# A change to a kernel

A Trainium2 kernel in Tile. Each change is traced through the code before it is run; then its result is given, and at the end why.

## The inputs

From the reference program:

~~~python
D_MODEL = 1024
BATCH = 1
SEQ = 256
DEPTH = 1
CHUNK = 64
N_META = 16
Q_BLOCK = 128
EPS = 1e-6
GLA_HEADS = 4
GLA_DK = 64
GLA_DV = 128
GLA_GATE_RANK = 16
GLA_TAU = 16.0
GLA_QK = GLA_HEADS * GLA_DK
GLA_VW = GLA_HEADS * GLA_DV
MLA_HEADS = 4
MLA_Q_RANK = 256
MLA_KV_RANK = 128
MLA_NOPE = 128
MLA_ROPE = 64
MLA_V = 128
MLA_OUT = MLA_HEADS * MLA_V
ROPE_BASE = 10000.0
D_MIX = GLA_VW + MLA_OUT
IN_WIDTHS = (GLA_QK, GLA_QK, GLA_VW, GLA_VW, GLA_GATE_RANK, MLA_Q_RANK, MLA_KV_RANK, MLA_ROPE)
D_IN = sum(IN_WIDTHS)
N_GROUPS = 8
EXPERTS_PER_GROUP = 8
N_EXPERTS = N_GROUPS * EXPERTS_PER_GROUP
TOP_K = 2
D_EXPERT = 512
MOE_BLOCK = 128
DEPTH_2 = 2
N_MEM = 256
N_MIXERS = 2
D_MIX_2 = D_MODEL
XA_HEADS = 4
XA_HEAD_DIM = D_MODEL // 16
D_XA = XA_HEADS * XA_HEAD_DIM
D_TOK = D_MIX_2 - D_XA
CONV_WIDTH = 3
ML_HEADS = 4
ML_HEAD_DIM = D_TOK // ML_HEADS
ML_CHUNK = 64
QK_CONV_WIDTH = 4
D_FF = 256 * int(math.ceil(8 * D_MODEL / 3 / 256))
LN_EPS = 1e-5
def setup_inputs(seed=0):
    out = dict(first_inputs(seed))
    for name, value in second_inputs(seed + 1).items():
        if name != "x":
            out[name + "_2"] = value
    return out
def setup_inputs(seed=0):
    import zlib
    import numpy as np
    out = dict(_drawn_inputs(seed))
    spreads = {}
    factors = {'gla_out_norm': 17.936,
     'mla_q_norm': 5.203,
     'mla_kv_norm': 6.314,
     'router_group_b': 33.719,
     'router_expert_b': 21.985,
     'head_norm_g_2': 29.938,
     'gla_b_a': 3.688,
     'ffn_norm': 7.242}
    for name, (base, spread) in spreads.items():
        noise = np.random.default_rng([zlib.crc32(name.encode()), seed]).standard_normal(out[name].shape)
        drawn = base * np.exp(spread * noise) if base else spread * noise
        out[name] = __import__('jax').numpy.asarray(drawn.astype(out[name].dtype))
    for name, factor in factors.items():
        out[name] = (out[name] * factor).astype(out[name].dtype)
    return out
~~~

## The kernel

This version passes the check below. Parts that the changes do not touch are left out, as marked.

~~~python
import math
from contextlib import ExitStack
import numpy as np
import concourse.bacc as _bacc
import concourse.bass as bass
import concourse.tile as tile
from concourse import bass_utils, mybir
F32 = mybir.dt.float32
F32R = mybir.dt.float32r
I32 = mybir.dt.int32
AF = mybir.ActivationFunctionType
ALU = mybir.AluOpType
AX = mybir.AxisListType
PSUM = bass.MemoryType.PSUM
P = 128
D = 1024
KD = D // P
NX = 256
NM = 16
NT = NX + NM
EPS = 1e-6
LN_EPS = 1e-5
ALL, UPPER, LOWER = (0, 1, 2), (0, 2), (1,)
FFN = [(512 * c, 512) for c in range(5)] + [(2560, 256)]
# ... lines 25 to 27 left out
    same = (s // 64) == (t // 64)
# ... lines 29 to 57 left out
        at = 0
# ... lines 59 to 63 left out
CONSTS, COFF = _consts()
class MixT:
    def __init__(self, lo, hi, n):
        self.lo, self.hi, self.n = lo, hi, n
    def __getitem__(self, idx):
        p, b, k = idx
        k0 = k.start if isinstance(k, slice) else k
        n = self.n
        if k0 < n:
            return self.lo[p, b, k]
        return self.hi[p, b, slice(k.start - n, k.stop - n) if isinstance(k, slice) else k - n]
class Kern:
    def __init__(self, ctx, tc, ins, out):
# ... lines 77 to 79 left out
        self.cp = ctx.enter_context(tc.tile_pool(name="cp", bufs=1))
        self.psp = ctx.enter_context(tc.tile_pool(name="psp", bufs=8, space=PSUM))
# ... lines 82 to 84 left out
        self.after, self.chains, self.fillers, self.now = None, [], [], 0.0
        self.mk = self.cp.tile([P, 2, 2, NX], F32, name="mk")
        self.mv = self.cp.tile([P, 2, 2, 4, 65], F32, name="mv")
        self.cst = [self.cp.tile(list(CONSTS[0].shape), F32, name="cst0"), None]
    def c(self, name, rows=P, cols=None):
        q, at, w = COFF[name]
        return self.cst[q][:rows, at:at + (cols or w)]
    def ps(self, name="ps", shape=(P, 512)):
        self.n += 1
        return self.psp.tile([P, 512], F32, tag="b", name=f"{name}{self.n}")
    def T(self, out, in_):
        p = in_.shape[0]
        self.nc.tensor.transpose(out, in_, self.c("ident", p, p))
    def mm(self, out, lhsT, rhs, start=True, stop=True, **kw):
        self.nc.tensor.matmul(out, lhsT, rhs, start=start, stop=stop, **kw)
    def slot(self, shape, name, pool=None):
        self.n += 1
        n = int(np.prod(shape[1:]))
        assert n <= 2048
        if pool is None:
            pool = self.ring[self.at % len(self.ring)]
            self.at += 1
        t = pool.tile([P, 2048], F32, tag="w", name=f"{name}{self.n}")
        v = t[:, :n]
        if len(shape) == 3:
            v = v.rearrange("p (a b) -> p a b", b=shape[2])
        return v
    def set_ring(self, *pools):
        self.ring = [p for p in pools for _ in range(p.bufs)]
        self.at = 0
    def load(self, shape, src, name, q=None, pool=None):
        t = self.slot(shape, name, pool=pool)
        (q or self.nc.sync).dma_start(t, src)
        return t
    def rms(self, pool, st, eps, name):
        nc = self.nc
        mv = pool.tile([P, 2], F32, name=name + "mv")
        nc.vector.bn_aggr(mv, st)
        r, x = (pool.tile([P, 1], F32, name=name + q) for q in "rx")
        nc.vector.scalar_tensor_tensor(x, mv[:, 0:1], mv[:, 0:1], mv[:, 1:2], ALU.mult, ALU.add)
        nc.vector.tensor_scalar(x, x, eps, 0.5, ALU.add, ALU.mult)
        self.rsqrt(pool, r, x, name)
        return r
    def rsqrt(self, pool, out, hx, name):
        nc = self.nc
        nc.vector.tensor_scalar(out.bitcast(I32), hx.bitcast(I32), 1, None, ALU.logical_shift_right)
        nc.vector.tensor_scalar(out.bitcast(I32), out.bitcast(I32), -1.0, float(0x5EF759DF), ALU.mult, ALU.add)
        t = pool.tile(list(out.shape), F32, tag=f"nt{out.shape[1]}", name=name + "nt")
        for j in range(3):
            if out.shape[1] == 1:
                nc.vector.scalar_tensor_tensor(t, out, hx, out, ALU.mult, ALU.mult)
            else:
                nc.vector.tensor_mul(t, out, out)
                nc.vector.tensor_mul(t, t, hx)
            nc.vector.scalar_tensor_tensor(out, t, 1.5, out, ALU.subtract, ALU.mult, reverse0=True)
    def bc(self, col, shape):
        return col.unsqueeze(2).to_broadcast(shape)
    def load_cols(self, rows):
        p = self.ps()
        self.T(p[:, :P], rows)
        self.cols = self.cp.tile([P, AT], F32, name="vcols")
        self.nc.vector.tensor_copy(self.cols, p[:, :AT])
    def col(self, name):
        at, n = COLS[name]
        return self.cols[:, at:at + n]
    class Chain:
        def __init__(self, gen):
            self.gen, self.due, self.done = gen, 0.0, False
    def chain(self, gen):
        c = self.Chain(gen)
        self.chains.append(c)
        self.step(c)
        return c
    def step(self, c):
        try:
            c.due = self.now + next(c.gen)
        except StopIteration:
            c.done = True
            self.chains.remove(c)
    def finish(self, c):
        while c is not None and not c.done:
            self.step(c)
    def poll(self):
        while True:
            due = [c for c in self.chains if c.due <= self.now]
            if not due:
                return
            self.step(min(due, key=lambda c: c.due))
    def wait(self, c):
        self.until(lambda: c is None or c.done)
    def until(self, met):
        while not met():
            due = [x for x in self.chains if x.due <= self.now]
            if due:
                self.step(min(due, key=lambda x: x.due))
            elif self.fillers:
                self.fill()
            else:
                self.now = min(x.due for x in self.chains)
    def fill(self):
        cost, fn = self.fillers.pop(0)
        fn()
        self.now += cost
    def unit(self, cost, fn):
        fn()
        self.now += cost
        self.poll()
    def phase_a(self):
# ... lines 193 to 196 left out
        pw = right.enter_context(tc.tile_pool(name="pw", bufs=1, side="right"))
        self.hl = right.enter_context(tc.tile_pool(name="hla", bufs=4, side="right"))
        left = ExitStack()
        sb = left.enter_context(tc.tile_pool(name="pa", bufs=1))
        pb = left.enter_context(tc.tile_pool(name="pb", bufs=1, reuse_waits="tile"))
        def t4(shape, name):
            return pb.tile(shape, F32, tag="t4", bufs=6, name=name)
        def t2(shape, name):
            return sb.tile(shape, F32, tag="t2", bufs=6, name=name)
        def wcols(c0, n):
            return [load() for load in self.cols_w(w_in, c0, n, "win")]
        toks = ((0, NM), (NM, P), (NM + P, P))
        met = t4([NM, D], "met")
        gx = self.mp.tile([P, 2, D], F32, tag="oh", name="gx")
        one = sb.tile([1, P], F32, name="one")
# ... lines 212 to 220 left out
        wa2 = sb.tile([P, 256], F32, name="wa2")
        rows = sb.tile([P, P], F32, name="vrows")
        self.cst[1] = sb.tile(list(CONSTS[1].shape), F32, name="cst1")
        for dst, name in ((rows, "rows"), (wa2, "wa2"), (self.cst[1], "cst1")):
            nc.sync.dma_start(dst, i[name])
        self.router_params()
        kra = sb.tile([P, NT], F32, name="kra")
        uT = [pw.tile([P, KD, NT], F32R, tag=f"uT{q}", name=f"uT{q}") for q in range(2)]
# ... lines 229 to 232 left out
        x01 = self.mp.tile([P, 2, D], F32, tag="xs", name="x01")
        xs = [x01[:, 0], x01[:, 1], gx[:, 1]]
        nc.gpsimd.tensor_mul(xs[2][:NM], met, gr)
        for j in (2, 0, 1):
            src, n = blocks[j][:2]
            ms, r = (sb.tile([P, 1], F32, name=f"u{q}{j}") for q in "mr")
# ... lines 239 to 257 left out
        nc.gpsimd.memset(kra, 1.0)
        def zpart(dst, ws, hf, c0, n, t0, passes=(0, 1, 2)):
            hi, lo = ws
            def go():
                for q in passes:
                    for k in range(4):
                        w, y = ((hi, 0), (hi, 1), (lo, 0))[q]
                        self.mm(dst, w[:, k, c0:c0 + n], uT[y][:, 4 * hf + k, t0:], start=hf == 0 and q == 0 and k == 0,
                                stop=hf == 1 and q == 2 and k == 3)
            self.unit(4 * len(passes) * (NT - t0) / 2380, go)
        zkv = sb.tile([P, NT], F32, name="zkv")
        ksq = sb.tile([P, NT], F32, name="ksq")
        lae = self.mp.tile([P, 2, 3, 256], F32, tag="oh", name="la")
# ... lines 271 to 274 left out
        dec = pb.tile([P, 2, 5], F32, name="dec")
        def gates():
# ... lines 277 to 290 left out
            for j in range(2):
# ... lines 292 to 294 left out
                bl = sb.tile([P, 5], F32, name=f"bl{j}")
# ... lines 296 to 305 left out
        kn = pb.tile([P, 4, NT], F32, name="kn")
        kr = pb.tile([P, NT], F32, name="kr")
        va = self.mp.tile([P, 3, 4, 129], F32, tag="xg", name="va")
        nc.gpsimd.memset(va, 1.0)
        def wide(n, src, scale, name):
            out, x, t = (sb.tile([P, NT], F32, tag="rw" + q, name=name + q)[:, :n] for q in "oxt")
            nc.vector.tensor_scalar(x, src, 0.5 * scale, 0.5 * EPS, ALU.mult, ALU.add)
            nc.scalar.activation(out, x, AF.Ln, scale=2.0)
            nc.scalar.activation(out, out, AF.Exp, scale=-0.5)
            nc.vector.tensor_mul(t, out, out)
            nc.vector.tensor_mul(t, t, x)
            nc.vector.scalar_tensor_tensor(out, t, 1.5, out, ALU.subtract, ALU.mult, reverse0=True)
            return out
        def keys():
# ... lines 320 to 323 left out
            kvn = sb.tile([P, NT], F32, name="kvn")
# ... lines 325 to 329 left out
            t = sb.tile([P, NT], F32, tag="rwk", name="krt")
# ... lines 331 to 348 left out
        def queries():
# ... lines 350 to 359 left out
            for g in range(2):
# ... lines 361 to 363 left out
                qx = sb.tile([P, NX], F32, tag="qx", name=f"qx{g}")
# ... lines 365 to 372 left out
                t = sb.tile([P, NX], F32, tag="qt", name=f"qt{g}")
# ... lines 374 to 379 left out
        pr = [self.mp.tile([P, 4, w], F32, tag="y", bufs=2, name=f"pr{b}") for b, w in ((0, 144), (1, NT))]
# ... lines 381 to 386 left out
        def y_mla():
            if not yM:
                yM.extend(self.mp.tile([P, 4 * NT], F32R, tag="y", bufs=2, name=f"yM{q}")[:, :1024].rearrange(
                    "p (b k t) -> p b k t", b=2, k=4) for q in range(2))
            return yM
        def y_gla():
            if not yT:
                yT.extend(pw.tile([P, 2, 4, P], F32R, tag=f"uT{q}", name=f"yT{q}") for q in range(2))
            return yT
        def o_tile():
            if not late:
                late.append(self.mp.tile([P, 2, 4, P], F32, tag="xs", name="late"))
            return late[0]
        pm = self.mv.rearrange("p l m h d -> p (l m h d)")[:NM, :1024].rearrange("p (b g t) -> p b g t", b=2, g=4)
        yo = self.mk.rearrange("p b j m -> p b (j m)").rearrange("p b (g t) -> p b g t", t=P)
        def r_tile():
            if not rgs:
                rgs.append(self.mp.tile([P, 4, 512], F32, tag="oh", name="rg"))
            return rgs[0]
        def attend(b, *needs):
# ... lines 407 to 413 left out
            for g in range(4):
# ... lines 415 to 417 left out
                mx = pb.tile([P, 1], F32, name=f"mx{b}{g}")
# ... lines 419 to 443 left out
            for g2 in range(2):
# ... lines 445 to 451 left out
                rc = self.rp.tile([P, 2, 1], F32, name=f"rc{b}{g2}")
# ... lines 453 to 462 left out
        def gla():
# ... lines 464 to 493 left out
            S = t4([P, 2, 4, P], "S")
# ... lines 495 to 514 left out
            ss = pb.tile([P, 2, 4], F32, name="oss")
# ... lines 516 to 529 left out
            ri = self.rp.tile([P, 2, 4], F32, name="ori")
# ... lines 531 to 550 left out
        zp = {g[0]: self.ps("z") for g in groups}
        rest = [self.split(t, u == 0) for u, t in enumerate(rest)]
        wqb = self.load([P, 2, 768], i["mla_w_qb"].rearrange("p (k n) -> p k n", n=768), "wqb")
        wkvb = self.load([P, 1024], i["mla_w_kvb"], "wkvb")
        for n, c0, w, t0 in groups:
            zpart(zp[n][:w, t0:NT], rest[0], 0, c0, w, t0, (0, 1))
# ... lines 557 to 586 left out
        for hf in range(2):
            for n, c0, t0 in groups:
                zpart(zp[n][:, t0:NT], qk[hf], hf, c0, P, t0)
                if hf == 1 and n[0] == "k":
                    nc.scalar.copy(zk[:, int(n[1]), :], zp[n][:, :NT])
                elif hf == 1:
                    nc.vector.tensor_copy(zq[:, int(n[1]), :], zp[n][:, NM:NT])
        def tpart(dst, ws, hf, j):
            hi, lo = ws
            c0, n = toks[j]
            for k in range(4):
                x = [t[:, 4 * hf + k, c0:c0 + n] for t in uT]
                self.unit(0.65, lambda: self.mm3(dst[:n, :], x, (hi[:, k, :], lo[:, k, :]), hf == 0 and k == 0, hf == 1 and k == 3))
        v = self.mp.tile([P, 4, 512], F32, tag="xs", name="v")
        vp = [self.ps("v") for _ in range(4)]
        vf = [sb.tile([P, NT], F32, tag=f"rw{q}", name=f"vf{q}") for q in "oxtk"]
# ... lines 603 to 605 left out
        kdt = sb.tile([NM, 2, P], F32, name="kdt")
# ... lines 607 to 617 left out
        def values():
            yield 1.0
            for j, (c0, n) in enumerate(toks):
                p = self.ps()
                for f in range(4):
                    self.T(p[:n, f * P:f * P + P], vf[f][:, c0:c0 + n])
                nc.scalar.copy(v[:n, j, :], p[:n])
                yield 0.5
# ... lines 626 to 633 left out
        rdone.append(True)
        wo = [load() for load in self.rows_w(i["w_out"], 0, KD, "wo")]
        ws = {}
        acc, done = [None, None], False
        for group, b in (((2,), 0), ((2,), 1), ((3,), 0), ((3,), 1), ((0, 1), 0), ((0, 1), 1)):
            for q in group:
                if q not in ws:
                    ws[q] = self.split2(wo[q])
                self.wait(oc if q < 2 else ac[b])
            if not done:
                self.until(lambda: len(past) == 5)
                self.a_done(left)
# ... lines 646 to 648 left out
            def go(q, nh):
                hi, lo = ws[q]
                cs = slice(nh * 512, nh * 512 + 512)
                for k in range(2):
                    x = [t[:, b, 2 * q + k] for t in y_gla()] if q < 2 else [t[:, b, 2 * q + k - 4] for t in y_mla()]
                    self.mm3(acc[b][nh], x, (hi[:, k, cs], lo[:, k, cs]), q == 2 and k == 0, q == 1 and k == 1)
            for nh in range(2):
                for q in group:
# ... lines 657 to 661 left out
    def load_memory(self):
        nc, mp = self.nc, self.mp
        nc.gpsimd.memset(self.mv, 1.0)
        mem = [mp.tile([P, 4 * NT], F32, tag="y", bufs=2, name=f"mem{b}")[:, :D] for b in range(2)]
        for b in range(2):
            nc.sync.dma_start(mem[b], self.i["mem_2"][b * P:b * P + P, :])
        w = mp.tile([P, 2, D], F32, tag="oh", name="wkv0").rearrange("p a (c n) -> p (a c) n", n=512)
        v = self.kv_w(0)
        nc.sync.dma_start(w, v[:, 0:4, :])
        self.raw = mem, [w, self.load([P, 4, 512], v[:, 4:8, :], "wkv")]
    def a_done(self, left):
        left.close()
        self.mq = self.one.enter_context(self.tc.tile_pool(name="mq", bufs=1, reuse_waits="tile"))
        w3 = [self.one.enter_context(self.tc.tile_pool(name=f"w3{q}", bufs=1, reuse_waits="tile")) for q in range(7)]
        old = self.ring[self.at % len(self.ring):] + self.ring[:self.at % len(self.ring)]
        self.ring, self.at = old[:2] + w3 + old[2:], 0
    def router_params(self):
        nc, i, rp = self.nc, self.i, self.rp
        self.wr = rp.tile([P, 4, 2, 72], F32, name="wr")
        nc.sync.dma_start(self.wr.rearrange("p t q n -> p t (q n)"), i["wr"])
        self.br = rp.tile([P, 72], F32, name="br")
        nc.sync.dma_start(self.br, i["br"].partition_broadcast(P))
        self.lg = rp.tile([P, 2, 72], F32, name="lg")
    def route(self, b, acc):
        nc, h, wr = self.nc, self.h[:, b, :], self.wr
        st = self.rp.tile([P, 12], F32, name=f"rst{b}")
        for nh in range(2):
# ... lines 689 to 693 left out
        uT = self.mp.tile([P, KD, 2 * P], F32, tag="xg", name=f"ruT{b}")[:, :, :P]
# ... lines 695 to 702 left out
        if self.xs is None:
            self.xs = self.mp.tile([P, 2, D], F32, tag="xs", name="xs")
# ... lines 705 to 710 left out
    def router(self, sb):
        nc, rp, lg = self.nc, self.rp, self.lg
        V = nc.vector
        v3 = [P, 2, 8]
        def t3(name):
            return sb.tile([P, 2, 8], F32, name=name)
        def t2(name):
            return sb.tile([P, 2], F32, name=name)
        io = self.c("iota", P, 8).unsqueeze(1).to_broadcast(v3)
        def first_max(src, name):
            m, eq, ix, oh = t2(name + "m"), t3(name + "q"), t2(name + "i"), t3(name + "o")
            V.tensor_reduce(m, src, AX.X, ALU.max)
            V.tensor_tensor(eq, src, self.bc(m, v3), ALU.is_equal)
            V.scalar_tensor_tensor(eq, io, -100.0, eq, ALU.add, ALU.mult)
            V.tensor_reduce(ix, eq, AX.X, ALU.min)
            V.tensor_tensor(oh, eq, self.bc(ix, v3), ALU.is_equal)
            return m, oh
# ... lines 728 to 735 left out
        tmp = sb.tile([P, 2, 64], F32, tag="gt", name="etmp")
# ... lines 737 to 740 left out
        gt, eq = (sb.tile([P, 2, 64], F32, tag=n, name=n) for n in ("gt", "eq"))
# ... lines 742 to 747 left out
        V.tensor_tensor(eq, eq, self.c("before").unsqueeze(1).to_broadcast([P, 2, 64]), ALU.mult)
# ... lines 749 to 754 left out
        self.G = G = rp.tile([P, 2, 64], F32, name="G")
        sel = rp.tile([P, 2, 64], F32, tag="sel", name="sel")
        def spread(dst, src):
            for b in range(2):
                V.tensor_tensor(dst[:, b, :].rearrange("p (g e) -> p g e", e=8), self.bc(gsel[:, b, :], [P, 8, 8]),
                                src[:, b, :].unsqueeze(1).to_broadcast([P, 8, 8]), ALU.mult)
        spread(sel, o12)
# ... lines 762 to 773 left out
        self.rank = rank = rp.tile([P, 2, 64], F32, name="rank")
        V.tensor_tensor(rank, pv, sel, ALU.mult)
    def excess(self):
        nc, rp = self.nc, self.rp
        V = nc.vector
        self.Gov = Gov = rp.tile([P, 2, 64], F32, name="Gov")
        ov = rp.tile([P, 2, 64], F32, tag="sel", name="ov")
        V.tensor_scalar(ov, self.rank, 32.5, None, ALU.is_gt)
        V.tensor_mul(Gov, ov, self.G)
        oc = rp.tile([P, 1], F32, name="oc")
        V.tensor_reduce(oc, ov, AX.XY, ALU.add)
        p = self.ps()
        self.mm(p[:, 0:1], self.c("ones"), oc)
        self.over = rp.tile([1, 1], I32, name="over")
        V.tensor_copy(self.over, p[0:1, 0:1])
    def load_expert(self, e):
        i = self.i
        out = []
        for n, src in (("eg", "expert_w_gate"), ("eu", "expert_w_up"), ("ed", "expert_w_down")):
            k = 4 if n == "ed" else 2
            v = i[src][e].rearrange("p (t n) -> p t n", t=2 * k)
            out.append([self.load([P, k, 2048 // k], v[:, k * u:k * u + k, :], n) for u in range(2)])
        return out
    def gather(self, e0, parts=((0, 8),)):
        nc, mp = self.nc, self.mp
        oh = mp.tile([P, 2, 8, P], F32, tag="oh", name=f"oh{e0}")
        xg = mp.tile([P, KD, 256], F32, tag="xg", name=f"xg{e0}")
        for j, n in parts:
            shape = [P, 2, n, 32]
            nc.vector.tensor_tensor(oh[:, :, j:j + n, 0:32], self.rank[:, :, e0 + j:e0 + j + n].unsqueeze(3).to_broadcast(shape),
                                    self.c("iota").unsqueeze(1).unsqueeze(1).to_broadcast(shape), ALU.is_equal)
            for b in range(2):
                nc.vector.tensor_copy(oh[:, b, j:j + n, 32:].rearrange("p e (r s) -> p e r s", s=32),
                                      oh[:, b, j:j + n, 0:32].unsqueeze(2).to_broadcast([P, n, 3, 32]))
            for k in range(KD):
                p = self.ps()
                for b in range(2):
                    self.mm(p[:, :32 * n].rearrange("p (e s) -> p e s", s=32),
                            self.xs[:, b, :].rearrange("p (t x q) -> p t q x", q=2, x=P)[:, k // 2, k % 2, :],
                            oh[:, b, j:j + n, 0:32], start=b == 0, stop=b == 1)
                nc.scalar.activation(xg[:, k, 32 * j:32 * (j + n)], p[:, :32 * n], AF.Copy, scale=self.col("ffn")[:, k:k + 1])
            yield oh, xg
    def final_gain(self):
        nc = self.nc
        t = self.mp.tile([P, 2, D], F32, tag="xs", name="fing")
        nc.sync.dma_start(t[0:1, 1, :], self.i["final_norm"])
        for q in range(2):
            p = self.ps()
            self.mm(p, self.c("ones", 1), t[0:1, 1, q * 512:q * 512 + 512])
            nc.scalar.copy(t[:, 0, q * 512:q * 512 + 512], p)
        self.fing = t[:, 0]
    def first_ln(self, b):
        self.start_ln(b, None, None, EPS, self.fing, None, f"fin{b}", self.rp)
        self.ln[b].due += 3.0 * b
    def expert(self, e, w, oh, xg, then=None):
        nc, mp, mq = self.nc, self.mp, self.mq
        wg, wu, wd = w
        j = e % 8
        pg, pu = self.ps("pg"), self.ps("pu")
        for dst, wt in ((pg, wg), (pu, wu)):
            for k in range(KD):
                x = xg[:, k, 32 * j:32 * j + 32]
                for g in range(4):
                    c0 = (k % 2) * 512 + g * P
                    self.mm(dst[32 * g:32 * g + 32, :P], x, wt[k // 4][:, (k // 2) % 2, c0:c0 + P], start=k == 0, stop=k == KD - 1,
                            tile_position=(0, 32 * g))
        p = self.ps("pc")
        for b in range(2):
            self.T(p[:, b * P:b * P + P], oh[:, b, j, :])
        C = mq.tile([P, NX], F32, tag="C", bufs=2, name=f"C{e}")
        nc.scalar.copy(C, p[:, :NX])
        sg = mq.tile([P, P], F32, tag="sg", bufs=2, name=f"sg{e}")
        nc.scalar.activation(sg, pg[:, :P], AF.Silu)
        hg = mq.tile([P, P], F32, tag="hg", bufs=2, name=f"hg{e}")
        nc.vector.tensor_mul(hg, sg, pu[:, :P])
        if then is not None:
            self.fill()
        p = self.ps("pt")
        self.T(p[:, :P], hg)
        hT = mq.tile([P, P], F32, tag="hT", bufs=2, name=f"hT{e}")
        nc.vector.tensor_copy(hT, p[:, :P])
        if then is not None:
            self.fill()
        y = mp.tile([P, 4 * NT], F32, tag="y", bufs=2, name=f"y{e}")[:, :D]
        def down(nh):
            p = self.ps("pd")
            for k in range(4):
                self.mm(p[32 * k:32 * k + 32, :], hT[:, 32 * k:32 * k + 32], wd[nh][:, k, :], tile_position=(0, 32 * k))
            nc.scalar.copy(y[:, nh * 512:nh * 512 + 512], p)
        def add(b, nh):
            cs = slice(nh * 512, nh * 512 + 512)
            p = self.ps("po")
            self.mm(p, C[:, b * P:b * P + P], y[:, cs])
            nc.vector.scalar_tensor_tensor(self.h[:, b, cs], p, self.G[:, b, e:e + 1], self.h[:, b, cs], ALU.mult, ALU.add)
        if then is None:
            down(0)
            down(1)
            for b in range(2):
                for nh in range(2):
                    add(b, nh)
            return
        for nh in range(2):
            down(nh)
            for b in range(2):
                add(b, nh)
                if nh:
                    then(b)
    def overflow(self):
# ... lines 882 to 885 left out
        u2T = mp.tile([P, KD, NX], F32, tag="xg", name="ou")
        wgu = mp.tile([P, 2, D], F32, tag="oh", name="owg")
        wg, wu = (wgu[:, q].rearrange("p (t q n) -> p t q n", t=4, q=2) for q in range(2))
        wd = mp.tile([P, 4 * NT], F32, tag="y", bufs=2, name="owd")[:, :D]
        s = mq.tile([P, NX], F32, tag="C", bufs=2, name="os")
        gc = mq.tile([P, 2], F32, name="ogc")
        with tc.If(n > 0):
# ... lines 893 to 898 left out
            with tc.For_i(0, 64, 1) as e:
                po = [[self.ps("fo") for _ in range(2)] for _ in range(2)]
                nc.sync.dma_start(gc, self.Gov[:, :, bass.ds(e, 1)].rearrange("p b o -> p (b o)"))
                for f in range(4):
                    fs = slice(f * P, f * P + P)
                    for t in range(4):
                        for dst, src in ((wg, "expert_w_gate"), (wu, "expert_w_up")):
                            nc.sync.dma_start(dst[:, t], i[src][bass.ds(e, 1), :, t * D:t * D + D].rearrange(
                                "o p (q n) -> p (o q) n", q=2)[:, :, fs])
                    for nh in range(2):
                        at = (4 * nh + f) * 512
                        nc.sync.dma_start(wd[:, nh * 512:nh * 512 + 512],
                                          i["expert_w_down"][bass.ds(e, 1), :, at:at + 512].rearrange("o p n -> p (o n)"))
                    pp = []
                    for wt in (wg, wu):
# ... lines 914 to 919 left out
                    for b in range(2):
                        for nh in range(2):
                            self.mm(po[b][nh], s[:, b * P:b * P + P], wd[:, nh * 512:nh * 512 + 512],
                                    start=f == 0, stop=f == 3)
                for b in range(2):
                    for nh in range(2):
                        cs = slice(nh * 512, nh * 512 + 512)
                        nc.vector.scalar_tensor_tensor(h[:, b, cs], po[b][nh], gc[:, b:b + 1], h[:, b, cs],
                                                       ALU.mult, ALU.add)
    def moe(self, first, ne=64):
        oh, xg = self.slots
        for e in range(ne):
            if e == 2:
                oh, xg = next(first)
            elif e and e % 8 == 0:
                oh, xg = next(self.gather(e))
            while e > 1 and len(self.fillers) > (16 if e < ne - 2 else 10):
                self.fill()
            self.expert(e, self.load_expert(e), oh, xg, self.first_ln if e == ne - 1 else None)
            if e == 7:
                self.overflow()
            elif e == ne - 4:
                self.final_gain()
    def kv_w(self, l):
        return self.i["w_kv_mem_2"][l].rearrange("p (k n) -> p k n", n=512)
    def load_kv(self, l):
        v = self.kv_w(l)
        return [self.load([P, 4, 512], v[:, 4 * u:4 * u + 4, :], "wkv", pool=self.w4) for u in range(2)]
    def memory(self, raw):
        nc = self.nc
        mem, w0 = raw
        mT = self.tp.tile([P, KD, NX], F32, tag="t", name="memT")
        work = []
        def tr(b, g):
            p = self.ps()
            pv = p.rearrange("p (a b) -> p a b", b=P)
            for k in range(4):
                self.T(pv[:, k, :], mem[b][:, (4 * g + k) * P:(4 * g + k + 1) * P])
            nc.scalar.copy(mT[:, 4 * g:4 * g + 4, b * P:b * P + P], pv)
        def kv(l, w, j, u, st):
            if not w:
                w.extend(self.load_kv(l))
            if u == 0:
                st["p"] = self.ps()
            for k in range(2 * u, 2 * u + 2):
                if j < 2:
                    x = w[u // 2][:, k % 4, j * P:j * P + P], mT[:, k, :]
                else:
                    x = mT[:, k, (j - 2) * P:(j - 1) * P], w[u // 2][:, k % 4, 256:512]
                self.mm(st["p"][:, :NX], *x, start=k == 0, stop=k == KD - 1)
            if u == 3 and j < 2:
                nc.scalar.copy(self.mk[:, l, j, :], st["p"][:, :NX])
            elif u == 3:
                nc.scalar.copy(self.mv[:, l, j - 2, :, 0:64], st["p"][:, :256].rearrange("p (h d) -> p h d", d=64))
        for b in range(2):
            for g in range(2):
                work.append((0.45, lambda b=b, g=g: tr(b, g)))
        for l, w in enumerate((w0, [])):
            st = [{} for _ in range(4)]
            for j, u in [(j, 2 * v + u) for v in range(2) for j in range(4) for u in range(2)] if l == 0 else \
                    [(j, u) for j in range(4) for u in range(4)]:
                work.append((0.86, lambda a=(l, w, j, u, st[j]): kv(*a)))
        return work
    def pair(self, ctx):
        self.n += 1
        pool = ctx.enter_context(self.tc.tile_pool(name=f"hl{self.n}", bufs=1, side="right", reuse_waits="tile"))
        self.pairs.insert(0, pool)
        ctx.callback(self.pairs.remove, pool)
        return pool
    def split2(self, raw):
        self.n += 1
        k, n = raw.shape[1:]
        hi, lo = (self.hl.tile([P, 2048], F32R, tag="hl", name=f"w{q}{self.n}")[:, :k * n].rearrange("p (k n) -> p k n", n=n)
                  for q in "hl")
        for u in range(2):
            ks = slice(u * k // 2, (u + 1) * k // 2)
            self.nc.scalar.activation(hi[:, ks], raw[:, ks], AF.Copy)
            self.nc.vector.tensor_sub(lo[:, ks], raw[:, ks], hi[:, ks].bitcast(F32))
        return hi, lo
    def split(self, raw, gp=False, late=False, early=False, keep=False, defer=False):
        nc = self.nc
        self.n += 1
        k, n = raw.shape[1:]
        pool = self.hl
        if self.pairs:
            pool = self.pairs.pop(next(a for a, x in enumerate(self.pairs) if not keep or x not in self.brief))
            self.pairs.append(pool)
        hi, lo = (pool.tile([P, 2048], F32R, tag=f"hl{q if self.pairs else ''}", name=f"w{q}{self.n}")[:, :k * n].rearrange("p (k n) -> p k n", n=n)
                  for q in "hl")
# ... lines 1009 to 1014 left out
        with ExitStack() as order:
            if self.after is not None and not gp and not early:
                order.enter_context(self.tc.issue_after(self.after[1].ins))
            (nc.gpsimd if gp else nc.vector).tensor_sub(lo, raw, hi.bitcast(F32))
        return hi, lo
    def lower(self, w):
        if len(w) == 3:
            with self.tc.issue_after(self.after[1].ins):
                self.nc.vector.tensor_sub(w[1], w[2], w[0].bitcast(F32))
        return w[:2]
    def split_t(self, hi, lo, src):
        return (self.nc.scalar.activation(hi, src, AF.Copy),
                self.nc.vector.tensor_sub(lo, src, hi.bitcast(F32)))
    def mm3(self, out, x, w, start, stop):
        xh, xl = x
        wh, wl = w
        self.mm(out, xh, wh, start=start, stop=False)
        self.mm(out, xh, wl, start=False, stop=False)
        self.mm(out, xl, wh, start=False, stop=stop)
    def cols_w(self, w, c0, n, name="wc"):
        v = w[:, KD * c0:KD * c0 + KD * n].rearrange("p (k n) -> p k n", n=n)
        kk = 8 if n <= 256 else 4
        return [lambda k0=k0: self.load([P, kk, n], v[:, k0:k0 + kk, :], name) for k0 in range(0, KD, kk)]
    def rows_w(self, w, r0, nk, name="wr"):
        v = w.rearrange("p (k n) -> p k n", n=D)
        return [lambda k0=k0: self.load([P, 2, D], v[:, k0:k0 + 2, :], name) for k0 in range(r0 // P, r0 // P + nk, 2)]
    def xw(self, b, out, w, k0, passes=ALL):
        hi, lo = w[:2]
        kk, n = hi.shape[1:]
        def go():
            ks = range(k0, k0 + kk)
            for k, q in [(k, q) for q in passes for k in ks] if passes == UPPER else [(k, q) for k in ks for q in passes]:
                xh, xl = (t[:, b, k] for t in self.xT)
                x, y = ((xh, hi), (xh, lo), (xl, hi))[q]
                self.mm(out, x, y[:, k - k0, :], start=k == 0 and q == 0,
                        stop=k == KD - 1 and q == passes[-1] and passes != UPPER)
        self.unit(len(passes) * kk * n / 2380, go)
    def lnorm(self, b, y, alpha, eps, g, bt, name, sp, last=False):
        nc = self.nc
        x = self.h[:, b, :]
        st = sp.tile([P, 12], F32, tag="st", name="st" + name)
        for nh in range(2):
            cs = slice(nh * 512, nh * 512 + 512)
            if y is not None:
                nc.vector.scalar_tensor_tensor(x[:, cs], x[:, cs], alpha, y[nh], ALU.mult, ALU.add)
            nc.vector.bn_stats(st[:, 6 * nh:6 * nh + 6], x[:, cs])
        mv = sp.tile([P, 2], F32, tag="mv", name="mv" + name)
        nc.vector.bn_aggr(mv, st)
        v = sp.tile([P, 1], F32, tag="v", name="v" + name)
        r = sp.tile([P, 1], F32, tag="r", name="r" + name)
# ... lines 1065 to 1069 left out
        self.rsqrt(sp, r, v, name)
        if bt is None and b:
            yield 4.6
        xq = [x[:, q * 512:q * 512 + 512] for q in range(2)]
        for q in range(2):
# ... lines 1075 to 1080 left out
            if last:
                nc.sync.dma_start(self.out[b * P:b * P + P, cs], xq[q])
        if last:
            return
# ... lines 1085 to 1094 left out
    def start_ln(self, b, *args):
        self.ln[b] = self.chain(self.lnorm(b, *args))
    def ln_params(self, l, j):
        nc, i, sp = self.nc, self.i, self.lp
        g = sp.tile([P, D], F32, tag="lng", name=f"lng{l}{j}")
        b = sp.tile([P, D], F32, tag="lnb", name=f"lnb{l}{j}")
        nc.sync.dma_start(g, i["ln_g_2"][l, j:j + 1, :].partition_broadcast(P))
        nc.sync.dma_start(b, i["ln_b_2"][l, j:j + 1, :].partition_broadcast(P))
        return g, b
    def ffn_first(self, l, j, defer=False):
        wg, wu = (self.i[n][l, j] for n in ("ffn_w_gate_2", "ffn_w_up_2"))
        src = self.cols_w(wg, 0, 512) + self.cols_w(wu, 0, 512)[:1]
        return [self.split(x(), early=True, defer=defer) for x in src]
    def conv_first(self):
        w = self.i["w_in_conv_2"]
        return [self.split(self.cols_w(w, 512 * c, 512)[h](), early=True) for c, h in ((4, 0), (4, 1), (3, 0))]
    def mlstm_first(self):
        w = self.i["w_in_mlstm_2"]
        return [self.split(x(), early=True, keep=True) for x in self.cols_w(w, 3072, 264)]
    def ffn(self, l, j, ln, nxt):
        nc, i = self.nc, self.i
        last = nxt is None
        wg, wu, wd = (i[n][l, j] for n in ("ffn_w_gate_2", "ffn_w_up_2", "ffn_w_down_2"))
        g, bt = self.ln_params(l, ln)
        ctx = ExitStack()
        fp = ctx.enter_context(self.tc.tile_pool(name="fp", bufs=1))
# ... lines 1121 to 1127 left out
        def down(c, q, b, w, halves=(0, 1)):
# ... lines 1129 to 1132 left out
            def go():
                for nh in halves:
                    cs = slice(nh * 512, nh * 512 + 512)
                    for k in range(2):
                        x = [t[:, b, 2 * q + k] for t in hT[c]]
                        self.mm3(acc[b][nh], x, (hi[:, k, cs], lo[:, k, cs]),
                                 left[b][nh] == nkt and k == 0, left[b][nh] == 2 and k == 1)
                    left[b][nh] -= 2
            self.unit(1.3 * len(halves), go)
        def hidden_t(c, n):
            if c not in hT:
                hT[c] = [fp.tile([P, 2, 4, P], F32R, tag="hT", bufs=4, name=f"hT{c}{q}") for q in range(2)]
            return hT[c]
        def hidden(c, b):
            u = fp.tile([P, 512], F32, tag="hs", bufs=3, name=f"hs{c}{b}")
            nc.vector.tensor_mul(u, sg[c, b], pu[c, b])
            yield 3.0
            p = self.ps("ht")
            pv = p.rearrange("p (a b) -> p a b", b=P)
            for k in range(4):
                self.T(pv[:, k, :], u[:, k * P:k * P + P])
            self.split_t(*(t[:, b] for t in hidden_t(c, 512)), pv)
        def silu(key, p):
            sg[key] = fp.tile([P, 512], F32, tag="sg", bufs=2, name=f"sg{key[0]}{key[1]}")
            nc.scalar.activation(sg[key], p, AF.Silu)
        pg = {}
        def gu(c, which, h, b, w, passes=ALL):
# ... lines 1160 to 1162 left out
            self.wait(self.ln[b])
            if h == 0 and 0 in passes:
                ps[c, b] = self.ps("f" + which)
            self.xw(b, ps[c, b][:, :n], w, h * kk, passes)
            if (h + 1) * kk == KD and 1 in passes:
                if which == "g":
                    silu((c, b), ps[c, b])
                else:
                    hid[c, b] = self.chain(hidden(c, b))
        def guT(c, j, which, w):
# ... lines 1173 to 1176 left out
            for f in range(2):
                dst = p[:, f * NX:f * NX + NX]
                def go():
                    for k in range(KD):
                        for q, (x, y) in enumerate(((hi, 0), (hi, 1), (lo, 0))):
                            self.mm(dst, x[:, k, f * P:f * P + P], self.xT[y][:, :, k, :],
                                    start=k == 0 and q == 0, stop=k == KD - 1 and q == 2)
                self.unit(3 * KD * NX / 2380, go)
            if which == "g":
# ... lines 1186 to 1188 left out
            u = fp.tile([P, 512], F32, tag="hs", bufs=3, name=f"hs{c}{j}")
# ... lines 1190 to 1204 left out
        for c in range(1, nch):
            c0, n = chunks[c]
            for x in range(0, n, 256):
                for which, src in (("g", wg), ("u", wu)):
                    guT(c, x // 256, which, self.split(self.cols_w(src, c0 + x, 256)[0](), late=c == 1 and x == 0 and which == "g"))
            c0, n = chunks[c - 1]
            ws = self.rows_w(wd, c0, n // P)
            if c < nch - 1:
                for q, x in enumerate(ws):
                    w = self.split(x())
                    for b in range(2):
                        down(c - 1, q, b, w)
        ws += self.rows_w(wd, chunks[-1][0], 2)
        w = [None] * 3
        for b in range(2):
            for q, nh in ((0, 0), (1, 0), (0, 1), (2, 0), (1, 1), (2, 1)) if b == 0 else [(q, nh) for nh in range(2) for q in range(3)]:
                if w[q] is None:
                    w[q] = self.split(ws[q]())
                    if q == 2 and nxt:
                        self.first = nxt()
                down(nch - 2 + q // 2, q % 2, b, w[q], (nh,))
            self.start_ln(b, acc[b], 2.0 * self.alpha, 4 * LN_EPS, g, bt, f"f{l}{j}{b}", self.sp, last)
        ctx.close()
    def cross(self, l, b, q_bd, sb, tT, src):
# ... lines 1229 to 1238 left out
        pp = sb.tile([P, 4, NX], F32, tag="s4", bufs=3 + l, name=f"xp{l}{b}")
        for j in range(2):
# ... lines 1241 to 1244 left out
            mx = sb.tile([P, 2], F32, name=f"xm{l}{b}{j}")
# ... lines 1246 to 1250 left out
        pT = sb.tile([P, 2, 4, P], F32, tag="s4", bufs=3 + l, name=f"xpT{l}{b}")
# ... lines 1252 to 1263 left out
        rc = sb.tile([P, 4, 1], F32, name=f"xr{l}{b}")
        nc.vector.reciprocal(rc, pv[:, :, 64:65])
        o = self.mk[:, 0, b, :] if l else sb.tile([P, 256], F32, tag="xo", name=f"xo{l}{b}")
# ... lines 1267 to 1277 left out
        def go(part, b, nh):
            hi, lo = w[part]
            cs = slice(nh * 512, nh * 512 + 512)
            for k in range(2):
                x = [t[:, b, 2 * part + k] for t in tT]
                self.mm3(acc[b][nh], x, (hi[:, k, cs], lo[:, k, cs]), part == 3 and k == 0, part == 1 and k == 1)
# ... lines 1284 to 1297 left out
    def conv_mixer(self, l, nxt):
# ... lines 1299 to 1301 left out
        sb = ctx.enter_context(self.tc.tile_pool(name="cm", bufs=1))
        tx = [sb.tile([P, 2, 4, P], F32R, name=f"tx{q}") for q in range(2)]
        tT = [MixT(a, t, 4) for a, t in zip(self.xT, tx)]
        q_bd = sb.tile([P, 2, 2, NX], F32, name="xq_bd")
        nc.gpsimd.memset(q_bd, 0.0)
        vT = sb.tile([P, 2, 6, P + 2], F32, name="vT")
        oT = sb.tile([P, 2, 6, P], F32, name="oT")
# ... lines 1309 to 1311 left out
        def trans(u, n):
            p = self.ps("ct")
            pv = p[:, :n * P].rearrange("p (a b) -> p a b", b=P)
            for k in range(n):
                self.T(pv[:, k, :], u[:, k * P:k * P + P])
            return pv
        def carry(ks):
            nc.vector.tensor_copy(vT[:, 1, ks, 0:2], vT[:, 0, ks, P:])
        def conv(k, b):
            o = oT[:, b, k]
            nc.scalar.activation(o, vT[:, b, k, 0:P], AF.Copy, scale=cw[:, k:k + 1])
            for jj in (1, 2):
                nc.vector.scalar_tensor_tensor(o, vT[:, b, k, jj:jj + P], cw[:, 6 * jj + k:6 * jj + k + 1], o,
                                               ALU.mult, ALU.add)
        def end(c, b, p):
            u = sb.tile([P, 512], F32, tag="cu", bufs=3, name=f"cu{c}{b}")
# ... lines 1328 to 1353 left out
        def part(c, h, b, wc, passes=ALL):
            self.wait(self.ln[b])
            if h == 0 and 0 in passes:
                ps[c, b] = self.ps("cu")
            self.xw(b, ps[c, b], wc, 4 * h, passes)
            if h == 1 and 1 in passes:
                if c < 4:
                    self.finish(ends[c + 1, b])
                ends[c, b] = self.chain(end(c, b, ps[c, b]))
# ... lines 1363 to 1374 left out
        def needs(part, b):
            return xa[b] if part == 3 else ends[1 if part == 2 else 0, b]
        self.mix_out(l, tT, g, bt, needs, nxt)
        ctx.close()
    def mlstm_mixer(self, l, nxt):
# ... lines 1380 to 1382 left out
        sb = ctx.enter_context(self.tc.tile_pool(name="ml", bufs=1))
        w = i["w_in_mlstm_2"]
        ts = [slice(0, P), slice(P, NX)]
        tx = [sb.tile([P, 2, 2, P], F32R, name=f"tx{q}") for q in range(2)]
        tT = [MixT(a, t, 6) for a, t in zip(self.xT, tx)]
        q_bd = sb.tile([P, 2, 2, NX], F32, name="xq_bd")
        nc.gpsimd.memset(q_bd, 0.0)
        bg = sb.tile([P, 8], F32, name="bg")
        nc.scalar.dma_start(bg, i["b_gates_2"].partition_broadcast(P))
        cw = sb.tile([96, 64], F32, name="qcw")
        rows = sb.tile([64, 96], F32, name="qrows")
        nc.scalar.dma_start(rows, i["qk_conv_w_2"])
        ga = sb.tile([P, 2, 8], F32, name="ga")
        wT = sb.tile([P, 4, 3, P], F32, name="wT")
        ac = sb.tile([P, 20], F32, name="ac")
        def gates():
            lf, nlf = (sb.tile([P, 2, 4], F32, name=n) for n in ("lf", "nlf"))
# ... lines 1400 to 1412 left out
            sc = sb.tile([4, 4, 2, P], F32, tag="so", name="sc")
# ... lines 1414 to 1416 left out
            pm2 = sb.tile([4, 2, 2, 64 + P], F32, tag="mva", name="pm")
# ... lines 1418 to 1426 left out
            ml = sb.tile([4, 1], F32, name="mlast")
# ... lines 1428 to 1431 left out
            ax = sb.tile([4, P], F32, name="ax")
# ... lines 1433 to 1449 left out
        def gate_end(b, p):
            nc.vector.tensor_add(ga[:, b, :], p[:, 0:8], bg)
            u = sb.tile([P, 384], F32, tag="mq", bufs=2, name=f"mq{b}")[:, :256]
            nc.scalar.copy(u, p[:, 8:264])
            yield 3.0
            xa[b] = self.chain(self.cross(l, b, q_bd, sb, tT, u))
        qk, cvs = {}, {}
        def conv_end(c, b, p):
            if b == 0:
                qk[c] = sb.tile([96, 4, NX + 3], F32, tag="qk", bufs=2, name=f"qk{c}")
                nc.gpsimd.memset(qk[c][:, :, 0:3], 0.0)
            u = sb.tile([P, 384], F32, tag="mq", bufs=2, name=f"uq{c}{b}")
# ... lines 1462 to 1470 left out
            cv = cvs[c] = sb.tile([96, 4, NX], F32, tag="cv", bufs=4, name=f"cv{c}")
# ... lines 1472 to 1480 left out
        def heads(pair, *needs):
# ... lines 1482 to 1484 left out
            for b in range(2):
                if b not in hn:
                    hn[b] = sb.tile([P, 4, 192], F32, tag="s4", bufs=4, name=f"hn{b}")
                mvv = sb.tile([P, 2, 2], F32, name=f"mmv{b}{pair}")
# ... lines 1489 to 1501 left out
                for hh in range(2):
# ... lines 1503 to 1506 left out
                    dn = sb.tile([P, 1], F32, tag="dn", bufs=2, name=f"dn{b}{hd}")
# ... lines 1508 to 1511 left out
                    st = sb.tile([P, 6], F32, tag="mst", bufs=2, name=f"mst{b}{hd}")
                    nc.vector.bn_stats(st, hn[b][:, hd, :])
                    nc.vector.bn_aggr(mvv[:, hh, :], st)
                vv, rr = (sb.tile([P, 2], F32, name=f"{n}{b}{pair}") for n in ("mvv_", "mrr"))
# ... lines 1516 to 1521 left out
        def v_end(c0, n, b, p):
            a = c0 - 1536
            while a < c0 - 1536 + n:
                hd, e = a // 192, min((a // 192 + 1) * 192, c0 - 1536 + n)
                nc.scalar.copy(va[:, b, hd, a - 192 * hd:e - 192 * hd], p[:, a + 1536 - c0:e + 1536 - c0])
                a = e
        def out_end(b, *needs):
# ... lines 1529 to 1533 left out
            for k0, n in ((4, 2), (0, 4)):
# ... lines 1535 to 1538 left out
                yt = sb.tile([P, 4, P], F32, tag="s4", bufs=4, name=f"yt{b}{k0}")
# ... lines 1540 to 1543 left out
        def part(c0, n, h, b):
            if (c0, h) not in ws:
                ws[c0, h] = self.split(self.cols_w(w, c0, n)[h]())
            hi, lo = ws[c0, h]
            kk = hi.shape[1]
            self.wait(self.ln[b])
            if h == 0:
                ps[c0, b] = self.ps("mu")
            self.xw(b, ps[c0, b][:, :n], (hi, lo), kk * h)
            return ps[c0, b][:, :n] if (h + 1) * kk == KD else None
        G, Q = (3072, 264), [(384 * c, 384) for c in range(4)]
# ... lines 1555 to 1578 left out
        va = sb.tile([P, 2, 4, 193], F32, tag="mva", name="mva")
# ... lines 1580 to 1588 left out
        so = sb.tile([P, 2, 768], F32, tag="so", name="so")
        O = ((2304, 512), (2816, 256))
# ... lines 1591 to 1606 left out
    def block2(self):
# ... lines 1608 to 1612 left out
        self.lp = ctx.enter_context(tc.tile_pool(name="lp", bufs=1, reuse_waits="tile"))
        self.bp = ctx.enter_context(tc.tile_pool(name="bp", bufs=1, reuse_waits="tile"))
        self.sp = ctx.enter_context(tc.tile_pool(name="sp", bufs=2))
        self.xT = [self.bp.tile([P, 2, KD, P], F32R, name=f"xT{q}") for q in range(2)]
# ... lines 1617 to 1628 left out
    def run(self):
        nc, tc = self.nc, self.tc
        pool = tc.tile_pool
        self.w1 = self.ctx.enter_context(pool(name="w1", bufs=3))
        self.h = self.cp.tile([P, 2, D], F32, name="h")
        self.block1()
        self.set_ring(self.w1)
        self.block2()
    def block1(self):
        tc, pool = self.tc, self.tc.tile_pool
# ... lines 1639 to 1644 left out
        with tc.manual_schedule(engines={mybir.EngineType.PE}):
            self.rc = []
            self.phase_a()
            self.w4 = w4 = one.enter_context(pool(name="w4", bufs=5, side="right", reuse_waits="tile"))
            self.ring += [w4] * 5
            self.tp = one.enter_context(pool(name="tp", bufs=1, side="right", reuse_waits="tile"))
            self.fillers = self.memory(self.raw)
            with pool(name="rt", bufs=1, side="right") as rt:
# ... lines 1653 to 1664 left out
ROWS = (("ffn", "ffn_norm"), ("fin", "final_norm"), ("gla", "gla_out_norm"), ("qn", "mla_q_norm"),
        ("kvn", "mla_kv_norm"), ("hn", "head_norm_g_2"), ("cw", "conv_w_2"))
MIX = (("gla_w_a2", "gla_b_a"), ("router_group_w", "router_expert_w"), ("router_group_b", "router_expert_b"))
COLS, AT = {}, 0
# ... lines 1669 to 1671 left out
def by_rows(w, t=1):
    a, k, n = w.shape[:-2], w.shape[-2] // (P * t), w.shape[-1]
    return np.moveaxis(w.reshape(*a, k, P, t * n), -2, -3).reshape(*a, P, k * t * n)
def by_chunks(w, widths):
    at = np.concatenate([[0], np.cumsum(widths)])
    return np.concatenate([by_rows(w[..., a:b]) for a, b in zip(at, at[1:])], -1)
# ... lines 1678 to 1704 left out
def kernel(**inputs):
    arrays = prep(inputs)
    arrays = {"in_" + k: v for k, v in arrays.items()}
    nc = _bacc.Bacc("TRN2", target_bir_lowering=False, num_devices=1)
    ins = {k[3:]: nc.dram_tensor(k, list(v.shape), mybir.dt.from_np(v.dtype), kind="ExternalInput").ap()
           for k, v in arrays.items()}
    out = nc.dram_tensor("out", [NX, D], F32, kind="ExternalOutput")
    with tile.TileContext(nc) as tc:
        with ExitStack() as ctx:
            Kern(ctx, tc, ins, out.ap()).run()
    r = bass_utils.run_bass_kernel_spmd(nc, [arrays], core_ids=[0])
    return r.results[0]["out"].reshape(1, NX, D)
~~~

## The check

Each version is built for the chip and then run in the instruction-level simulator with its race detector on. The run must end, and the outputs must be finite and agree with the reference within bounds. A version can fail by a data race, a semaphore race, a deadlock, NaN or inf, wrong values, a read of memory that it has not written, or a refusal by the build. The simulator fills memory that was never written with NaN and refuses most reads of bytes that still belong to an earlier tile. Tile gives a tile its slot at its first write; tiles of one tag take their slots in the order in which the code first writes them, while other ready work may be reordered; a deadlock over slots is found when the kernel is built.

## Change 1, to the kernel above

~~~diff
--- before.py
+++ after.py
@@ -791,6 +791,8 @@
         out = []
         for n, src in (("eg", "expert_w_gate"), ("eu", "expert_w_up"), ("ed", "expert_w_down")):
             k = 4 if n == "ed" else 2
+            if n == "ed" and e == 61:
+                self.w_mem.extend(self.load_kv(1))
             v = i[src][e].rearrange("p (t n) -> p t n", t=2 * k)
             out.append([self.load([P, k, 2048 // k], v[:, k * u:k * u + k, :], n) for u in range(2)])
         return out
@@ -898,16 +900,16 @@
                     nc.vector.tensor_scalar_mul(u2T[:, k, b * P:b * P + P], p[:, :P], self.col("ffn")[:, k:k + 1])
             with tc.For_i(0, 64, 1) as e:
                 po = [[self.ps("fo") for _ in range(2)] for _ in range(2)]
-                nc.sync.dma_start(gc, self.Gov[:, :, bass.ds(e, 1)].rearrange("p b o -> p (b o)"))
+                nc.scalar.dma_start(gc, self.Gov[:, :, bass.ds(e, 1)].rearrange("p b o -> p (b o)"))
                 for f in range(4):
                     fs = slice(f * P, f * P + P)
                     for t in range(4):
                         for dst, src in ((wg, "expert_w_gate"), (wu, "expert_w_up")):
-                            nc.sync.dma_start(dst[:, t], i[src][bass.ds(e, 1), :, t * D:t * D + D].rearrange(
+                            nc.scalar.dma_start(dst[:, t], i[src][bass.ds(e, 1), :, t * D:t * D + D].rearrange(
                                 "o p (q n) -> p (o q) n", q=2)[:, :, fs])
                     for nh in range(2):
                         at = (4 * nh + f) * 512
-                        nc.sync.dma_start(wd[:, nh * 512:nh * 512 + 512],
+                        nc.scalar.dma_start(wd[:, nh * 512:nh * 512 + 512],
                                           i["expert_w_down"][bass.ds(e, 1), :, at:at + 512].rearrange("o p n -> p (o n)"))
                     pp = []
                     for wt in (wg, wu):
@@ -944,7 +946,7 @@
         return self.i["w_kv_mem_2"][l].rearrange("p (k n) -> p k n", n=512)
     def load_kv(self, l):
         v = self.kv_w(l)
-        return [self.load([P, 4, 512], v[:, 4 * u:4 * u + 4, :], "wkv", pool=self.w4) for u in range(2)]
+        return [self.load([P, 4, 512], v[:, 4 * u:4 * u + 4, :], "wkv") for u in range(2)]
     def memory(self, raw):
         nc = self.nc
         mem, w0 = raw
@@ -957,8 +959,6 @@
                 self.T(pv[:, k, :], mem[b][:, (4 * g + k) * P:(4 * g + k + 1) * P])
             nc.scalar.copy(mT[:, 4 * g:4 * g + 4, b * P:b * P + P], pv)
         def kv(l, w, j, u, st):
-            if not w:
-                w.extend(self.load_kv(l))
             if u == 0:
                 st["p"] = self.ps()
             for k in range(2 * u, 2 * u + 2):
@@ -974,7 +974,8 @@
         for b in range(2):
             for g in range(2):
                 work.append((0.45, lambda b=b, g=g: tr(b, g)))
-        for l, w in enumerate((w0, [])):
+        self.w_mem = []
+        for l, w in enumerate((w0, self.w_mem)):
             st = [{} for _ in range(4)]
             for j, u in [(j, 2 * v + u) for v in range(2) for j in range(4) for u in range(2)] if l == 0 else \
                     [(j, u) for j in range(4) for u in range(4)]:
~~~

### Trace

**Step 1. The hunks in order.**
- `load_expert`: at `n == "ed" and e == 61` it runs `self.w_mem.extend(self.load_kv(1))`. Two [P, 4, 512] F32 tiles with tag "w" come between the `eu` and `ed` tiles of expert 61.
- `overflow`: the DMAs into `gc`, `wg`/`wu` and `wd` move from `nc.sync` to `nc.scalar`.
- `load_kv`: `pool=self.w4` goes, so `slot` takes the next entry of `self.ring`.
- `kv`: the on-demand `if not w: w.extend(...)` goes.
- `memory`: the anonymous `[]` of layer 1 becomes `self.w_mem`, created there.

**Step 2. Is it the same list?** `self.w_mem = []` is followed by `for l, w in enumerate((w0, self.w_mem))`, and each filler binds `a=(l, w, j, u, st[j])`. The bound `w` is that list object, and `extend` changes it in place. `self.fillers = self.memory(self.raw)` is assigned before the `rt` part. No printed line rebinds `w_mem`. The name and the object agree.

**Step 3. Does a layer-1 filler run before the list is filled?** The count is 2·2 = 4 `tr` items, 2·4·2 = 16 items for layer 0 and 4·4 = 16 for layer 1, or 36 in all. The moe loop says `while e > 1 and len(self.fillers) > (16 if e < ne - 2 else 10)`.
- e = 0, 1: no fill here.
- e = 2: fills down to 16, so the 20 items of `tr` and layer 0 have run.
- e = 7, 30, 60: the length is 16 and nothing runs. `expert` calls `fill` only when `then is not None`, which is e = 63.
- e = 61: 61 < 62, so the limit is still 16. The while loop runs first, then `load_expert(61)` fills the list.
- e = 62: the limit is 10, so six layer-1 items run: j = 0 with u = 0..3, j = 1 with u = 0, 1. `w[0]` and `w[1]` exist.
- e = 63: the two `self.fill()` calls in `expert` leave 8.

An `until` in `block1` between the assignment and moe could also call `fill`. Those lines are left out; more than 20 items would have to go there for an IndexError. No printed line does that.

**Step 4. Shape and contents.** `slot` computes 4·512 = 2048, which meets `assert n <= 2048`, and returns the view `p (a b)` with b = 512. The source is `v[:, 4u:4u+4, :]`. The reader takes `w[u // 2][:, k % 4, ...]` with k = 0..7: k = 5 gives u = 2, tile 1, row 1. The source rows and the bytes per partition (8192) are unchanged. The whole tile is written by the DMA before the matmuls read it, and Tile tracks that dependency.

**Step 5. How long do the two tiles hold ring slots?** Layer 1 runs j outside and u inside, so both tiles are read up to the last items, j = 3, u = 1 for tile 0 and u = 3 for tile 1. Eight items are still pending after expert 63. Experts and fillers first-write PSUM tiles of the one tag `b`, in code order, so a load needed by expert 63 must not wait on these slots.

Put kv tile 0 at ring position p and kv tile 1 at p+1. Later loads are `ed` of 61 (2), expert 62 (6) and expert 63 (6): 14 loads, p+2 to p+15. A ring of 15 would bring the last `ed` tile to p again. In a one-buffer `w3` pool that load would wait for fillers placed on the PE after `down(1)`, which is a cycle. The ring length decides it.

**Step 6. Ring length.** `a_done` adds seven `w3` pools and block1 adds five `w4` entries, so the length is len(old) + 12. `w1` has `bufs=3`. The setting of the first ring is left out in `block1`. `wo = [load() for load in self.rows_w(i["w_out"], 0, KD, "wo")]` takes four tiles before any is split, and they are split in the order 2, 3, 0, 1. Likely len(old) is at least 4 and the ring at least 16. Position p+15 is then not p, and p+16 is not reached inside moe. The margin may be a single slot, but expert 63 does not meet the kv slots.

**Step 7. The other direction.** The kv load waits for the tile one ring length earlier. With 16 entries that is 16 tiles back, in expert 59 (tiles of 61: 4, of 60: 6, of 59: 6). Its matmuls come before those of 61 on the PE. Nothing in that wait leads back to the kv load, also if the ring is one or two longer.

**Step 8. After moe.** `tp`, which holds `memT`, and `w4` are both entered on `one`. The remaining fillers read `memT` from `tp`, as before, so they belong before that stack closes. The kv tiles may now sit in `w1`, which survives into `self.set_ring(self.w1)`. Tile makes a new `w1` tile wait for the kv readers. Those PE instructions precede block2 if the fillers are drained by the end of block1; the tail of `block1` is left out. A ring load between expert 63 and the drain is not visible either.

**Step 9. ACT queue in `overflow`: legal?** The Trainium skill's DMA page says plain DMAs issued from ACT are HWDGE, the same as from SP. All these are F32 to F32 with no cast, accumulate or transpose, between SBUF and SBUF or DRAM and SBUF; none touches PSUM. A `wg` DMA moves 128 × 2 runs of 512 bytes, far under 65,535 descriptors per engine. The index `bass.ds(e, 1)` comes from `tc.For_i`, whose back edge covers all engines. How the condition `n` is loaded is left out.

**Step 10. ACT order inside the loop.** Trip f = 0 loads `wg`, `wu` and `wd`. Trip f = 1 overwrites them, so its ACT DMAs wait for the PE reads of f = 0. Those need the `s` of f = 0, which rests on f = 0 work issued earlier. No dependency points from f = 0 to an f = 1 DMA, so the in-order ACT stream has an order without a cycle, and trip f = 3 and the next e repeat it. `gc` is overwritten after the vector reads of the previous e. Does the order of two DMAs on one queue carry any data? It is not relied upon: Tile puts completion waits on each consumer. Only `gc` reads SBUF (`Gov`), written by VectorE in `excess`, a cross-engine dependency that Tile tracks.

**Step 11. Space.** No pool or tile shape is added, so the allocated bytes stay the same. PSUM use in `kv` keeps one `self.ps()` per j.

**Step 12. Weighing.** The riskiest new access is the kv pair held in the ring past expert 63. It closes on the count of 14 following loads against a ring of likely at least 16 entries. The empty-list suspicion closes on the limit of 16 for e < 62. What remains open is the setting of the first ring, the hidden tail of `block1` and any hidden early filling. No fault is found on the printed lines, so the forecast is that the version builds and gives the same values.

Verdict before the run: it passes the check (chance of passing: 83 in 100).

### Result

The version passed the check. It also gave the right result on a Trainium2 chip.

## Why change 1 passed

A near version deadlocked:

~~~text
DeadlockException: Deadlock detected!
Tile eu1229_9287 (needed by I-9288, InstDMACopy from kernel.py::117) is waiting for a slot of tag 'w' of pool 'w32' (bufs=1); all of that tag's slots are held by wkv1188_9022.
Tile ed1230_9289 (needed by I-9290, InstDMACopy from kernel.py::117) is waiting for a slot of tag 'w' of pool 'w33' (bufs=1); all of that tag's slots are held by wkv1189_9024.
Tile wc1268_9625 (needed by I-9626, InstDMACopy from kernel.py::117) is waiting for a slot of tag 'w' of pool 'w1' (bufs=3); all of that tag's slots are held by eu1244_9401, eu1245_9403, wc1266_9620.
[cut]
~~~

From that version to this one:

~~~diff
--- before.py
+++ after.py
@@ -792,4 +792,6 @@
         for n, src in (("eg", "expert_w_gate"), ("eu", "expert_w_up"), ("ed", "expert_w_down")):
             k = 4 if n == "ed" else 2
+            if n == "ed" and e == 61:
+                self.w_mem.extend(self.load_kv(1))
             v = i[src][e].rearrange("p (t n) -> p t n", t=2 * k)
             out.append([self.load([P, k, 2048 // k], v[:, k * u:k * u + k, :], n) for u in range(2)])
@@ -934,6 +936,4 @@
             elif e and e % 8 == 0:
                 oh, xg = next(self.gather(e))
-            if e == ne - 4:
-                self.w_mem.extend(self.load_kv(1))
             while e > 1 and len(self.fillers) > (16 if e < ne - 2 else 10):
                 self.fill()
~~~

The fragile point is how long layer 1's two `wkv` tiles hold their ring slots. Each is read until the last fillers (`j` = 3). Eight items are still pending after expert 63, so no expert load may come round to those slots. Experts and fillers first-write PSUM tiles of the one tag `b`, in code order, so those fillers stay behind the expert's matmuls.

The near version called `load_kv(1)` at `e == ne - 4`, before expert 60's loads. Counting `self.n` from `wkv1188_9022` reproduces the printed names. Expert 60 takes 1190 to 1195, expert 61 takes 1208 to 1213, and expert 62 starts at 1226. `eu1229_9287` is the 17th ring load after `wkv1188_9022`, and `ed1230_9289` the 17th after `wkv1189_9024`. The message says they wait for exactly those holders, so the ring has 17 entries. Expert 62 needs slots whose readers come after its own matmuls on PE: a cycle.

With `if n == "ed" and e == 61:` the load sits between `eu` and `ed` of expert 61. After the first `wkv` come the second, then 2 + 6 + 6 = 14 expert loads, the last at distance 15. A distance of 17 is not reached in `moe`. The rule comes from the code (ring order, pool `bufs`, PE order); the message fixes the length.

The trace in hindsight. The forecast was right. Steps 5 to 7 decided it: 14 expert loads follow the pair, against a ring of at least 16. The recount gives 36 fillers, 20 run by e = 2, six at e = 62, two in expert 63, 8 left. Step 6 gave only a likely lower bound, because the first ring is set in lines left out. The near version's message makes it 17, so `old` had five entries and one entry stays unused between expert 63's last load and reuse. Steps 3 and 8 rested on the hidden part of `block1` for early fillers and the later drain. The pass settles that no filler met an empty list and that no slot cycle follows `moe`. Step 9's ACT queue move is part of the version that gave the right result on the chip; those DMAs run only under `tc.If(n > 0)`, and nothing printed shows whether that branch was taken.

To carry over. When a prefetch into a round-robin ring of slots is moved, count the later ring loads whose consumers come before the prefetched tile's last reader in the order that the engine has to keep (here that of the first writes of one PSUM tag). Keep that distance below the ring length.
